# A change to a kernel

A Trainium2 kernel in Tile for eight cores. Each change is traced through the code before it is run; then its result is given, and at the end why.

## The inputs

From the reference program:

~~~python
D_MODEL = 1024
BATCH = 1
SEQ = 256
DEPTH = 2
ATTN_HEADS = 8
ATTN_HEAD_DIM = 64
ATTN_WIDTH = ATTN_HEADS * ATTN_HEAD_DIM
MOBA_BLOCK = 256
MOBA_TOPK = 3
Q_CHUNK = 16
SGU_GROUPS = 8
SGU_WIDTH = 512
SGU_GROUP_DIM = SGU_WIDTH // SGU_GROUPS
SGU_CHUNK = 128
SSM_WIDTH = 512
SSM_GROUP_DIM = 16
SSM_GROUPS = SSM_WIDTH // SSM_GROUP_DIM
SSM_STATE = 64
N_BRANCHES = 3
OFF_K = ATTN_WIDTH
OFF_V = 2 * ATTN_WIDTH
OFF_SGU = 3 * ATTN_WIDTH
OFF_SSM = OFF_SGU + 2 * SGU_WIDTH
OFF_GATE = OFF_SSM + SSM_WIDTH
IN_COLS = OFF_GATE + N_BRANCHES * D_MODEL
D_FF_DENSE = 2816
N_EXPERTS = 8
TOP_K = 2
D_FF_EXPERT = 3584
N_DENSE = (DEPTH + 1) // 2
N_MOE = DEPTH // 2
DN_ALPHA = (2.0 * DEPTH) ** 0.25
DN_BETA = (8.0 * DEPTH) ** -0.25
LN_EPS = 1e-5
kernel_name = 'hybrid_moba_sgu_s5_moe_deepnorm'
~~~

The reference program's inputs, by name, type and shape, before any split over the cores:

~~~text
x: bfloat16 [1, 256, 1024]
w_in: bfloat16 [2, 1024, 6144]
gate_bias: bfloat16 [2, 3, 1024]
sgu_ws: bfloat16 [2, 8, 128, 128]
sgu_bias: bfloat16 [2, 8, 128]
sgu_ln_g: bfloat16 [2, 8, 64]
sgu_ln_b: bfloat16 [2, 8, 64]
ssm_lam_re: bfloat16 [2, 32, 64]
ssm_lam_im: bfloat16 [2, 32, 64]
ssm_log_dt: bfloat16 [2, 32]
ssm_b_re: bfloat16 [2, 32, 64, 16]
ssm_b_im: bfloat16 [2, 32, 64, 16]
ssm_c_re: bfloat16 [2, 32, 16, 64]
ssm_c_im: bfloat16 [2, 32, 16, 64]
ssm_d: bfloat16 [2, 512]
ssm_w_glu: bfloat16 [2, 512, 512]
ssm_b_glu: bfloat16 [2, 512]
p_attn: bfloat16 [2, 512, 1024]
p_sgu: bfloat16 [2, 512, 1024]
p_ssm: bfloat16 [2, 512, 1024]
w_out: bfloat16 [2, 1024, 1024]
ln1_g: bfloat16 [2, 1024]
ln1_b: bfloat16 [2, 1024]
ffn_w_gate: bfloat16 [1, 1024, 2816]
ffn_w_up: bfloat16 [1, 1024, 2816]
ffn_w_down: bfloat16 [1, 2816, 1024]
moe_router: bfloat16 [1, 1024, 8]
moe_router_bias: bfloat16 [1, 8]
moe_w_gate: bfloat16 [1, 8, 1024, 3584]
moe_w_up: bfloat16 [1, 8, 1024, 3584]
moe_w_down: bfloat16 [1, 8, 3584, 1024]
ln2_g: bfloat16 [2, 1024]
ln2_b: bfloat16 [2, 1024]
~~~

## The kernel

This version passes the check below. Parts that the changes do not touch are left out, as marked.

~~~python
import math
import numpy as np
import ml_dtypes
from concourse import mybir
import concourse.bass as bass
BF = mybir.dt.bfloat16
F32 = mybir.dt.float32
U32 = mybir.dt.uint32
I32 = mybir.dt.int32
AF = mybir.ActivationFunctionType
ALU = mybir.AluOpType
AX = mybir.AxisListType
G8 = [list(range(8))]
ALPHA = 4.0 ** 0.25
EPS = 1e-5
NEG = -1.0e30
MAGIC = 12582912.0
NRING = 16
NP = 9
def input_shard_spec():
    ax = ("core_a", "core_b", "hbm")
    return {
# ... lines 23 to 60 left out
def kernel(tc, ins, outs):
    nc = tc.nc
    out = outs[0]
    V, S, T, P, D = nc.vector, nc.scalar, nc.tensor, nc.gpsimd, nc.sync
# ... lines 65 to 69 left out
    with ExitStack() as es:
# ... lines 71 to 74 left out
        def pst(name, dt=F32, shape=None):
            return ps.tile(shape or [128, 512], dt, name=name, tag="b")
        warm = cst.tile([128, 2], F32, name="warm")
        V.memset(warm[:, 0:1], 0.0)
        epsc = cst.tile([128, 1], F32, name="epsc")
        V.memset(epsc[:], EPS)
        x_rows = [act.tile([128, 1024], BF, name="x_rows", tag=f"A4{a}") for a in range(2)]
        for a in range(2):
            D.dma_start(out=x_rows[a][:], in_=ins["x"][0, 128 * a:128 * a + 128, :])
        lre = cst.tile([128, 4], BF, name="lre")
        lim = cst.tile([128, 4], BF, name="lim")
        ldt = cst.tile([128, 4], BF, name="ldt")
        cf = cst.tile([128, NP + 72], F32, name="cf")
        identt = cst.tile([128, 128], BF, name="identt")
        with nc.allow_non_contiguous_dma("small parameter loads"):
# ... lines 90 to 95 left out
            P.dma_start(out=lre[:], in_=ins["ssm_lam_re"][:, :, :].rearrange("l (h g) p -> (g p) (l h)", g=2))
        ident = identt[:]
        S.activation(warm[:, 1:2], warm[:, 0:1], AF.Exp)
        nval, iota8 = cf[:, 0:NP + 64], cf[:, NP + 64:NP + 72]
        pid = D.partition_id()
        cbr = cst.tile([128, 640], BF, name="cbr")
        causal, tril, ustrict, ones, iota1 = (cbr[:, 128 * k:128 * k + 128] for k in range(5))
        b_re = cst.tile([128, 4, 16], BF, name="b_re")
        b_im = cst.tile([128, 4, 16], BF, name="b_im")
        cn = cst.tile([64, 2, 128], BF, name="cn")
        dsk = cst.tile([128, 2], BF, name="dsk")
        with nc.allow_non_contiguous_dma("small parameter loads"):
            P.dma_start(out=b_re[:], in_=ins["ssm_b_re"][:, :, :, :].rearrange("l (h g) p i -> (g p) (l h) i", g=2))
            P.dma_start(out=b_im[:], in_=ins["ssm_b_im"][:, :, :, :].rearrange("l (h g) p i -> (g p) (l h) i", g=2))
            for ri, nm in enumerate(("ssm_c_re", "ssm_c_im")):
                for q in range(4):
                    P.dma_start(out=cn[16 * q:16 * q + 16, ri, :].rearrange("i (g p) -> i g p", g=2),
                                in_=ins[nm][q // 2, 2 * (q % 2):2 * (q % 2) + 2].rearrange("g i p -> i g p"))
        gate_on = [None]
        def dma(out, in_):
            ld = D.dma_start(out=out, in_=in_)
            if gate_on[0] is not None:
                tc.add_manual_dep(ld.ins, gate_on[0], mybir.DependencyInfo(mybir.DependencyClass.Sync, mybir.DependencyReason.DATA), reason="send first")
        def load_wqkv(l):
            t = ring.tile([128, 4096], BF, name="wa", tag="rg")
            w = t[:, 0:3072].rearrange("p (k a c) -> p k a c", k=8, a=6)
            src = ins["w_in"][l].rearrange("(k p) (a r c) -> p k a r c", p=128, r=8, c=64)
            for a in (5, 0, 1, 3, 2, 4):
                if l == 0 and a == 3:
                    dma(cbr[:], cb_d[:, 128:768])
                dma(w[:, :, a, :], src[:, :, a, bass.ds(pid, 1), :].rearrange("p k r c -> p k (r c)"))
            return w, t[:, 3072:4096]
        def load_wgate(l):
            t = ring.tile([128, 4096], BF, name="wb", tag="rg")
            w = t[:, 0:3072].rearrange("p (k b c) -> p k b c", k=8, b=3)
            src = ins["w_in"][l, :, 3072:].rearrange("(k p) (b r c) -> p k b r c", p=128, r=8, c=128)
            for b in range(3):
                dma(w[:, :, b, :], src[:, :, b, bass.ds(pid, 1), :].rearrange("p k r c -> p k (r c)"))
            return w
        def load_tail(l, wo):
            t = ring.tile([128, 4096], BF, name="wc", tag="rg")
            glu = t[:, 0:2048].rearrange("p (a n) -> p a n", a=4)
            pp = t[:, 2048:3584].rearrange("p (b a n) -> p b a n", b=3, a=4)
            for b, nm in ((1, "p_sgu"), (0, "p_attn")):
                dma(pp[:, b], ins[nm][l].rearrange("(p a) n -> p a n", a=4))
            dma(glu, ins["ssm_w_glu"][l].rearrange("(p a) n -> p a n", a=4))
            dma(pp[:, 2], ins["p_ssm"][l].rearrange("(p a) n -> p a n", a=4))
            dma(wo, ins["w_out"][l])
            return glu, pp, wo
        wqkv0, wo0 = load_wqkv(0)
        with nc.allow_non_contiguous_dma("small parameter loads"):
            wsr = act.tile([128, 2, 128], BF, name="wsr")
            P.dma_start(out=wsr[:], in_=ins["sgu_ws"][:, 0].rearrange("l t s -> t l s"))
            sbias = cst.tile([1, 2, 128], BF, name="sbias")
            P.dma_start(out=sbias[:], in_=ins["sgu_bias"][:, 0, :].rearrange("l t -> (l t)").rearrange("(o l t) -> o l t", o=1, l=2))
            slng = cst.tile([128, 2, 64], BF, name="slng")
            P.dma_start(out=slng[:], in_=ins["sgu_ln_g"][:, 0, :].partition_broadcast(128))
            slnb = cst.tile([128, 2, 64], BF, name="slnb")
            P.dma_start(out=slnb[:], in_=ins["sgu_ln_b"][:, 0, :].partition_broadcast(128))
            for g2 in range(2):
                P.dma_start(out=dsk[64 * g2:64 * g2 + 64, :], in_=ins["ssm_d"][:, :].rearrange("l c -> c l"))
            wgate0 = load_wgate(0)
            gbr = cst.tile([14, 128], BF, name="gbr")
# ... lines 159 to 161 left out
            lnr = cst.tile([64, 128], BF, name="lnr")
            for v, nm in enumerate(("ln1_g", "ln1_b", "ln2_g", "ln2_b")):
                D.dma_start(out=lnr[16 * v:16 * v + 16, :], in_=ins[nm][:, :].rearrange("l (k p) -> (l k) p", p=128))
            xo = act.tile([32, 1024], BF, name="xo", tag="xo")
            D.dma_start(out=xo[:], in_=ins["x"][0].rearrange("(r t) d -> r t d", t=32)[bass.ds(pid, 1), :, :].rearrange("r t d -> (r t) d"))
            oh = cst.tile([128, 8], F32, name="oh")
            D.dma_start(out=oh[:], in_=eye_d[bass.ds(pid, 1), :].rearrange("o e -> (o e)").partition_broadcast(128))
        onesm = cst.tile([128, 128], F32, name="onesm")
# ... lines 170 to 172 left out
        with nc.allow_non_contiguous_dma("small parameter loads"):
            rtb = cst.tile([128, 8, 8], BF, name="rtb")
            D.dma_start(out=rtb[:], in_=ins["moe_router"][0].rearrange("(k p) e -> p k e", p=128))
            rbias = cst.tile([1, 8], BF, name="rbias")
# ... lines 177 to 181 left out
        def load_gu(dst_list, src):
            t = ring.tile([128, 4096], BF, name="rg", tag="rg")
            t = t[:].rearrange("p (k f) -> p k f", k=8)
            dma(t, src)
            dst_list.append(t)
        def load_d(dst_list, src):
            t = ring.tile([128, 4096], BF, name="rd", tag="rg")
            t = t[:].rearrange("p (f d) -> p f d", f=4)
            dma(t, src)
            dst_list.append(t)
        def q_ffn_gu():
            for lst, nm in ((fgl, "ffn_w_gate"), (ful, "ffn_w_up")):
                t = ring.tile([128, 4096], BF, name="fg", tag="rg")
                t = t[:, 0:2816].rearrange("p (k f) -> p k f", k=8)
                dma(t, ins[nm][0].rearrange("(k p) f -> p k f", p=128))
                lst.append(t)
        def q_ffn_d():
            t = ring.tile([128, 4096], BF, name="fd", tag="rg")
            t = t[:, 0:3072].rearrange("p (k f) -> p k f", k=3)
            dma(t[:, 0:2, :], ins["ffn_w_down"][0, 0:256].rearrange("(k p) d -> p k d", p=128))
            dma(t[0:96, 2, :], ins["ffn_w_down"][0, 256:352])
            fdl.append(t)
        fgl, ful, fdl, w1, htl = [], [], [], {}, []
        def q_w1a():
            w1["qkv"], w1["wo"] = load_wqkv(1)
        def q_w1b():
            w1["gate"] = load_wgate(1)
        def q_w1c():
            w1["tail"] = load_tail(1, w1["wo"])
        def q_ht():
            t = ring.tile([128, 4096], BF, name="hT", tag="rg")
            htl.append(t[:, 0:3584].rearrange("p (f s) -> p f s", f=28))
        moe = []
        for c in range(7):
            moe.append(lambda c=c: load_gu(wgs, gsrc[:, :, 512 * c:512 * c + 512]))
            moe.append(lambda c=c: load_gu(wus, usrc[:, :, 512 * c:512 * c + 512]))
        for c in range(7):
            moe.append(lambda c=c: load_d(wds, dsrc[c]))
        moe.insert(14, q_ht)
        windows = {
            "Y0": [q_ffn_gu, q_ffn_d], "R0": [q_w1a], "X1": [q_w1b, q_w1c], "RF": moe[0:2], "X2": moe[2:6],
            "Y1": moe[6:8], "R1": moe[8:10], "X3": moe[10:],
        }
        def window(key):
            gate_on[0] = cc.last_trigger.ins.name
            for f in windows[key]:
                f()
            gate_on[0] = None
        def ex(shape, name):
            return cst.tile(shape, BF, name=name)
        YA = [ex([128, 4, 256], "YA")] * 2
        YB = [ex([128, 4, 256], "YB")] * 2
        YC = [ex([128, 4, 2, 128], "YC")] * 2
        RE = [ex([128, 8, 128], f"RE{h}") for h in range(2)]
        REq = [ex([128, 8, 64], f"REq{h}") for h in range(2)]
        XA = [ex([128, 4, 256], f"XA{h}") for h in range(2)]
        XB = [ex([128, 4, 256], f"XB{h}") for h in range(2)]
        CW = ex([128, 2, 8], "CW")
        rows = lambda t: t[:].rearrange("p k f -> p (k f)").rearrange("p (a d) -> p a d", a=2)
        X1, X2 = XA, XB
        X3, XO = [rows(t) for t in XB], [rows(t) for t in XA]
        shared = [t[:] for t in (YA[0], YB[0], YC[0], RE[0], RE[1], REq[0], REq[1], XA[0], XA[1], XB[0], XB[1], CW)]
        cc = es.enter_context(tc.collective(replica_groups=G8, shared_outs=shared, sems=24))
        sem_it = iter(cc.sems)
        def gather(dst, srcs_dsts, pattern, **kw):
            sem = next(sem_it)
            n = 0
            for d_ap, s_ap in srcs_dsts:
                n += cc.remote_dma_broadcast_einops(d_ap, s_ap, remote_sem=sem, repeat=pattern, **kw)
            cc.wait_inc(sem, n, acquire=[dst])
        def alltoall(dst, src):
            sem = next(sem_it)
            n = cc.remote_dma_broadcast_einops(dst, src, remote_sem=sem, rearrange="R p S f -> S p R f")
            cc.wait_inc(sem, n, acquire=[dst])
        xT0 = X2
        for a in range(2):
            for h in range(2):
                pt = pst("ptx", BF, [128, 4, 128])
                for k in range(4):
                    T.transpose(pt[:, k, :], x_rows[a][:, 128 * (4 * h + k):128 * (4 * h + k) + 128], ident)
                (V.tensor_copy if h == 0 else S.copy)(xT0[h][:, :, 128 * a:128 * a + 128], pt[:])
        res = act.tile([128, 8, 32], F32, name="nres", bufs=2)
        def own_residual():
            pto = pst("pto", BF, [128, 8, 32])
            for k in range(8):
                T.transpose(pto[:, k, :], xo[:, 128 * k:128 * k + 128], ident[0:32, 0:32])
            V.tensor_copy(res[:], pto[:])
        So = cst.tile([128, 2, 3, 5, 64], BF, name="So")
        ZT = cst.tile([128, 2, 2, 2, 128], BF, name="ZT")
        Kst = cst.tile([128, 256], BF, name="Kst")
        dec = cst.tile([128, 2, 2, 64], F32, name="dec")
        V.memset(So[:], 0.0)
        V.memset(Kst[64:128, 0:64], 0.0)
        def small(shape, name, dt=F32, tag=None):
            return act.tile(shape, dt, name=name, tag=tag or name)
        NV = NP + 64
        sn = cst.tile([128, 4, NV], F32, name="sn")
        cs = cst.tile([128, 4, NV], F32, name="cs")
        pre = small([128, 4, NP], "pre")
        pim = small([128, 4, NP], "pim")
        mg = small([128, 4, NP], "mg")
        bbr = small([128, 4, 16], "bbr")
        bbi = small([128, 4, 16], "bbi")
        dtv = small([128, 4], "dtv")
        S.activation(dtv[:], ldt[:], AF.Exp)
        def frac(dst, tmp, src):
            V.tensor_scalar(tmp, src, MAGIC, MAGIC, ALU.add, ALU.subtract)
            V.tensor_tensor(dst, src, tmp, ALU.subtract)
        def ssm_powers(l):
            L = slice(2 * l, 2 * l + 2)
            def s2(name):
                return small([128, 2], name)[:]
            def bc(ap, n):
                return ap.unsqueeze(2).to_broadcast([128, 2, n])
            limf, lref, are, aim, f1, rr, t1, t2, t3, t4, den, nr, qre, qim = (
                s2(n) for n in ("limf", "lref", "are", "aim", "f1", "rr", "t1", "t2", "t3", "t4", "den", "nr", "qre", "qim"))
            V.tensor_copy(limf, lim[:, L])
            V.tensor_mul(aim, limf, dtv[:, L])
            V.tensor_scalar(f1, aim, 1.0 / (2 * math.pi), None, ALU.mult)
            frac(f1, rr, f1)
            nvb = nval.unsqueeze(1).to_broadcast([128, 2, NV])
            ph = small([128, 2, NV], "ph", tag="u1")
            pr = small([128, 2, NV], "pr", tag="u2")
            V.tensor_tensor(ph[:], nvb, bc(f1, NV), ALU.mult)
            V.tensor_copy(lref, lre[:, L])
            frac(ph[:], pr[:], ph[:])
            V.tensor_mul(are, lref, dtv[:, L])
            V.tensor_tensor(mg[:, L], nvb[:, :, 0:NP], bc(are, NP), ALU.mult)
            S.activation(mg[:, L], mg[:, L], AF.Exp)
            sh = small([128, 2, NV], "sh", tag="u3")
            S.activation(sh[:], ph[:], AF.Sin, scale=math.pi)
            S.activation(sn[:, L], ph[:], AF.Sin, scale=2 * math.pi)
            V.tensor_mul(t1, lref, lref)
            V.tensor_mul(t2, limf, limf)
            V.tensor_add(den, t1, t2)
            V.reciprocal(den, den)
            V.tensor_mul(sh[:], sh[:], sh[:])
            V.tensor_scalar(cs[:, L], sh[:], -2.0, 1.0, ALU.mult, ALU.add)
            V.tensor_mul(pim[:, L], mg[:, L], sn[:, L, 0:NP])
            V.tensor_mul(pre[:, L], mg[:, L], cs[:, L, 0:NP])
            V.tensor_scalar(nr, pre[:, L, 5], -1.0, None, ALU.add)
            ni = pim[:, L, 5]
            V.tensor_mul(t2, ni, limf)
            V.tensor_mul(t3, ni, lref)
            V.tensor_mul(t1, nr, lref)
            V.tensor_mul(t4, nr, limf)
            V.tensor_add(t1, t1, t2)
            V.tensor_sub(t3, t3, t4)
            V.tensor_mul(qre, t1, den)
            V.tensor_mul(qim, t3, den)
            bt = small([128, 4, 2, 16], "bt", tag="bt")
            V.tensor_tensor(bt[:, 0], b_re[:, L], bc(qre, 16), ALU.mult)
            V.tensor_tensor(bt[:, 1], b_im[:, L], bc(qim, 16), ALU.mult)
            V.tensor_tensor(bt[:, 2], b_re[:, L], bc(qim, 16), ALU.mult)
            V.tensor_tensor(bt[:, 3], b_im[:, L], bc(qre, 16), ALU.mult)
            V.tensor_tensor(bbr[:, L], bt[:, 0], bt[:, 1], ALU.subtract)
            V.tensor_tensor(bbi[:, L], bt[:, 2], bt[:, 3], ALU.add)
        cT = small([128, 2, 4, 16], "cT")
        cTn = small([128, 4, 16], "cTn")
        dskf = small([128, 2], "dskf")
        def ssm_prep(l):
            Gz = act.tile([128, 2, 2, 4, 64], BF, name="Gz", tag="t2a")
            V.memset(Gz[:], 0.0)
            if l == 1:
                ssm_powers(l)
            L = slice(2 * l, 2 * l + 2)
            def prods(eng, ar, ai, lo, n):
                pw_ = act.tile([128, 4, 2, 5, 16], F32, name="pw_", tag="gts" if lo == 0 else "t2c")
                A = [a.unsqueeze(2).to_broadcast([128, 2, n, 16]) for a in (ar, ai)]
                B = [b[:, L, lo:lo + n].unsqueeze(3).to_broadcast([128, 2, n, 16]) for b in (pre, pim)]
                o = [pw_[:, j, :, 0:n, :] for j in range(4)]
                eng.tensor_tensor(o[0], A[0], B[0], ALU.mult)
                eng.tensor_tensor(o[1], A[1], B[1], ALU.mult)
                eng.tensor_tensor(o[2], A[0], B[1], ALU.mult)
                eng.tensor_tensor(o[3], A[1], B[0], ALU.mult)
                return o
            if l == 0:
                ptc = pst("ptc", BF, [128, 2, 64])
                for ri in range(2):
                    T.transpose(ptc[:, ri, :], cn[:, ri, :], ident[0:64, 0:64])
                S.copy(cT[:].rearrange("p r q i -> p r (q i)"), ptc[:])
                S.mul(cTn[:].rearrange("p q i -> p (q i)"), ptc[:, 1, :], -1.0)
                P.tensor_copy(dskf[:], dsk[:])
            o = prods(V, bbr[:, L, :], bbi[:, L, :], 0, 4)
            for h in range(2):
                for g2 in range(2):
                    sl, c0 = slice(64 * g2, 64 * g2 + 64), 16 * (2 * h + g2)
                    V.tensor_tensor(Gz[sl, h, 0, :, c0:c0 + 16], o[0][sl, h], o[1][sl, h], ALU.subtract)
                    V.tensor_tensor(Gz[sl, h, 1, :, c0:c0 + 16], o[2][sl, h], o[3][sl, h], ALU.add)
            for ri in range(2):
                P.tensor_copy(dec[:, ri, :, :], mg[:, L, 8:9].to_broadcast([128, 2, 64]))
            P.memset(dec[:].rearrange("p r h m -> p (r h) m")[:, :, 0:1], 0.0)
            o = prods(P, cT[:, 0, L, :], cTn[:, L, :], 4, 5)
            for h in range(2):
                for g2 in range(2):
                    sl, c0 = slice(64 * g2, 64 * g2 + 64), 16 * (2 * h + g2)
                    P.tensor_tensor(So[sl, h, 0, :, c0:c0 + 16], o[0][sl, h], o[1][sl, h], ALU.add)
                    P.tensor_tensor(So[sl, h, 2, :, c0:c0 + 16], o[3][sl, h], o[2][sl, h], ALU.subtract)
            V.tensor_scalar(So[:, :, 1].rearrange("p h r c -> p h (r c)"), So[:, :, 0].rearrange("p h r c -> p h (r c)"), -1.0, None, ALU.mult)
            return Gz
        def ssm_prep_inputs(l, Gz):
            for h in range(2):
                ptz = pst("ptz", BF, [128, 2, 2, 128])
                for ri in range(2):
                    for kk in range(2):
                        T.transpose(ptz[:, ri, kk, :], Gz[:, h, ri, 2 * kk:2 * kk + 2, :].rearrange("p r c -> p (r c)"), ident)
                if h == 0:
                    S.copy(ZT[:, h], ptz[:])
                else:
                    V.tensor_copy(ZT[:, h], ptz[:])
        def ssm_prep_intra(l, Gz):
            ptk = pst("ptk", F32, [128, 4, 64])
            for tau in range(4):
                first = True
                for h in range(2):
                    for ri in range(2):
                        for dup in range(2):
                            T.matmul(ptk[64 * dup:64 * dup + 64, tau, :], Gz[:, h, ri, 3 - tau, :], So[:, h, 2 * ri, 0, :],
                                     start=first, stop=(h == 1 and ri == 1))
                        first = False
            S.copy(Kst[0:64, :], ptk[0:64].rearrange("p t c -> p (t c)"))
            S.copy(Kst[64:128, 64:256], ptk[64:128, 0:3].rearrange("p t c -> p (t c)"))
            V.scalar_tensor_tensor(Kst[:, 0:128], ident, dskf[:, l:l + 1], Kst[:, 0:128], ALU.mult, ALU.add)
        wsT = cst.tile([128, 2, 128], BF, name="wsT")
        gbc = cst.tile([128, 14], F32, name="gbc")
        lnc = cst.tile([128, 64], F32, name="lnc")
        lnv = lnc[:].rearrange("p (v l k) -> p v l k", v=4, l=2)
        def small_prep():
            wsm = act.tile([128, 2, 128], BF, name="wsm", tag="wsm")
            P.tensor_tensor(wsm[:], wsr[:], tril.unsqueeze(1).to_broadcast([128, 2, 128]), ALU.mult)
            ptw = pst("ptw", BF, [128, 2, 128])
            for l in range(2):
                T.transpose(ptw[:, l, :], wsm[:, l, :], ident)
            S.copy(wsT[:], ptw[:])
            ptg = pst("ptg", BF, [128, 14])
            T.transpose(ptg[:], gbr[:], ident[0:14, 0:14])
            S.mul(gbc[:], ptg[:], 0.5)
            ptl = pst("ptl", BF, [128, 64])
            T.transpose(ptl[:], lnr[:], ident[0:64, 0:64])
            S.copy(lnc[:], ptl[:])
        def rsqrt(v, shape, tag):
            y = act.tile(shape, F32, name="y_" + tag)
            w = act.tile(shape, F32, name="w_" + tag)
            yi, vi = y[:].bitcast(I32), v.bitcast(I32)
            V.tensor_scalar(yi, vi, 1, None, ALU.arith_shift_right)
            V.tensor_scalar(yi, yi, -1.0, 1597463007.0, ALU.mult, ALU.add)
            for it in range(2):
                V.tensor_tensor(w[:], y[:], y[:], ALU.mult)
                V.scalar_tensor_tensor(w[:], w[:], -0.5, v, ALU.mult, ALU.mult)
                V.scalar_tensor_tensor(v if it == 1 else y[:], w[:], 1.5, y[:], ALU.add, ALU.mult)
        H = [slice(4 * h, 4 * h + 4) for h in range(2)]
        def layernorm(psums, resid, l, which, emit, after_sqrt=None):
            rs = act.tile([128, 2, 8, 32], F32, name="rs")
            s2 = act.tile([128, 2, 2, 32], F32, name="s2")
            pm = pst("pm", F32, [128, 2, 32])
            for h in range(2):
                V.scalar_tensor_tensor(rs[:, 0, H[h]], resid[:, H[h]], ALPHA, psums[h], ALU.mult, ALU.add)
                S.activation(rs[:, 1, H[h]], rs[:, 0, H[h]], AF.Square)
                V.tensor_reduce(s2[:, h, 0, :], rs[:, 0, H[h]].rearrange("p k t -> p t k"), AX.X, ALU.add)
            for h in range(2):
                V.tensor_reduce(s2[:, h, 1, :], rs[:, 1, H[h]].rearrange("p k t -> p t k"), AX.X, ALU.add)
                T.matmul(pm[:], onesm, s2[:, h], start=(h == 0), stop=(h == 1))
            st = act.tile([128, 3, 32], F32, name="st")
            mu, var, sd = (st[:, i, :] for i in range(3))
            bch = lambda v: [lnv[:, v, l, H[h]].unsqueeze(2).to_broadcast([128, 4, 32]) for h in range(2)]
            bct = lambda v: v.unsqueeze(1).to_broadcast([128, 4, 32])
            gcol, bcol = bch(2 * which), bch(2 * which + 1)
            xm = act.tile([128, 8, 32], F32, name="xm")
            V.tensor_copy(mu, pm[:, 0, :])
            V.scalar_tensor_tensor(var, mu, -1.0, mu, ALU.mult, ALU.mult)
            V.tensor_tensor(var, var, pm[:, 1, :], ALU.add)
            sq_ins = S.activation(sd, var, AF.Sqrt, bias=epsc[:])
            if after_sqrt is not None:
                S.activation(warm[:, 1:2], sd[:, 0:1], after_sqrt)
            for h in range(2):
                V.tensor_tensor(xm[:, H[h]], rs[:, 0, H[h]], bct(mu), ALU.subtract)
            V.reciprocal(sd, sd)
            for h in range(2):
                V.tensor_tensor(xm[:, H[h]], xm[:, H[h]], gcol[h], ALU.mult)
            for h in range(2):
                V.tensor_tensor(xm[:, H[h]], xm[:, H[h]], bct(sd), ALU.mult)
                emit(h, xm[:, H[h]], bcol[h])
            return sq_ins
        def reduce_partials(pieces):
            out_ = []
            for rcvs in pieces:
                pr_ = pst("prs", F32, [128, 128])
                o = 0
                for rcv in rcvs:
                    w = rcv.shape[2]
                    for r in range(8):
                        T.matmul(pr_[:, o:o + w], ident, rcv[:, r], start=(r == 0), stop=(r == 7))
                    o += w
                out_.append(pr_[:].rearrange("p (k t) -> p k t", t=32))
            return out_
        def after(b_, a_):
            tc.add_manual_dep(b_.ins, a_.ins.name, mybir.DependencyInfo(mybir.DependencyClass.NoSync, mybir.DependencyReason.DATA), reason="table order")
        def preload_sqrt(ev):
            sq = S.activation(warm[:, 1:2], warm[:, 0:1], AF.Sqrt)
            tc.add_manual_dep(sq.ins, ev.ins.name, mybir.DependencyInfo(mybir.DependencyClass.NoSync, mybir.DependencyReason.DATA), reason="table load")
        def send_partial(h, pw, scale=1.0):
            part = act.tile([128, 8, 4, 32], BF, name="part", tag=f"A4{h}")
            for j in range(2):
                dst = part[:, :, 2 * j:2 * j + 2, :]
                src = pw[j][:].rearrange("p k (s t) -> p s k t", t=32)
                if j == 0:
                    V.tensor_scalar(dst, src, scale, None, ALU.mult)
                else:
                    ev = S.mul(dst, src, scale)
            if h == 1:
                preload_sqrt(ev)
            alltoall(RE[h][:], part[:].rearrange("p s k t -> p s (k t)"))
        def mixer(l, xT, wqkv, wgate, tail):
            glu, pp, wo = tail
            def xr(k):
                return xT[k // 4][:, k % 4, :]
            p3 = pst("p3", F32, [128, 256])
            for k in range(8):
                T.matmul(p3[0:64, :], wqkv[:, k, 5, :], xr(k), start=(k == 0), stop=(k == 7))
                T.matmul(p3[64:128, :], wqkv[:, k, 5, :], xr(k), start=(k == 0), stop=(k == 7))
            su = act.tile([128, 2, 64], BF, name="su")
# ... lines 503 to 516 left out
            qk = act.tile([64, 2, 256], BF, name="qk")
            S.copy(qk[:, 0, :], p1[0:64, :])
            (S.copy if l == 0 else V.tensor_copy)(qk[:, 1, :], pk[:])
            psc = pst("psc", F32, [128, 384])
            T.matmul(psc[:, 0:128], qk[:, 0, 0:128], qk[:, 1, 0:128], start=True, stop=False)
            T.matmul(psc[:, 0:128], ident, causal, start=False, stop=True)
            T.matmul(psc[:, 128:384], qk[:, 0, 128:256], qk[:, 1, :], start=True, stop=False)
            T.matmul(psc[:, 256:384], ident, causal, start=False, stop=True)
            if l == 0:
                Gz = ssm_prep(0)
                ssm_prep_inputs(0, Gz)
            pg = pst("pg", F32, [128, 2, 2, 64])
            for ri in range(2):
                for h in range(2):
                    for kk in range(2):
                        T.matmul(pg[:, ri, h, :], ZT[:, h, ri, kk, :], su[:, kk, :], start=(kk == 0), stop=(kk == 1))
            gts = act.tile([128, 3, 256], F32, name="gts", tag="gts")
            pgts = {}
            def gate_mm(b):
                pgts[b] = pst("pgt", F32, [128, 256])
                for k in range(8):
                    T.matmul(pgts[b][:], wgate[:, k, b, :], xr(k), start=(k == 0), stop=(k == 7))
            def gate_tanh(b):
                S.activation(gts[:, b, :], pgts[b][:], AF.Tanh, bias=gbc[:, 3 * l + b:3 * l + b + 1], scale=0.5)
            gate_mm(0)
            gate_mm(2)
            if l == 1:
                gate_mm(1)
            mx = act.tile([128, 2], F32, name="mx")
            V.tensor_reduce(mx[:, 0:1], psc[:, 0:128], AX.X, ALU.max)
            V.tensor_reduce(mx[:, 1:2], psc[:, 128:384], AX.X, ALU.max)
            nm = act.tile([128, 2], F32, name="nm")
            V.tensor_scalar(nm[:], mx[:], -0.125, None, ALU.mult)
            pe = act.tile([128, 384], BF, name="pe")
            sm = act.tile([128, 2], F32, name="sm")
            S.activation(pe[:, 0:128], psc[:, 0:128], AF.Exp, bias=nm[:, 0:1], scale=0.125, accum_out=sm[:, 0:1])
            exp_ins = S.activation(pe[:, 128:384], psc[:, 128:384], AF.Exp, bias=nm[:, 1:2], scale=0.125, accum_out=sm[:, 1:2])
            V.reciprocal(sm[:], sm[:])
            pn = act.tile([128, 384], BF, name="pn")
            (S.mul if l == 0 else V.tensor_scalar_mul)(pn[:, 0:128], pe[:, 0:128], sm[:, 0:1])
            (S.mul if l == 0 else V.tensor_scalar_mul)(pn[:, 128:384], pe[:, 128:384], sm[:, 1:2])
            ctb = cs[:, 2 * l:2 * l + 2, NP:].unsqueeze(1).to_broadcast([128, 2, 2, 64])
            stb = sn[:, 2 * l:2 * l + 2, NP:].unsqueeze(1).to_broadcast([128, 2, 2, 64])
            ra = act.tile([128, 2, 2, 64], F32, name="ra", tag="u0")
            rb = act.tile([128, 2, 2, 64], F32, name="rb", tag="u1")
            V.tensor_tensor(ra[:], pg[:], ctb, ALU.mult)
            V.tensor_tensor(rb[:], pg[:], stb, ALU.mult)
            vv = act.tile([128, 2, 2, 64], F32, name="vv", tag="u2")
            V.tensor_tensor(vv[:, 0], ra[:, 0], rb[:, 1], ALU.add)
            V.tensor_tensor(vv[:, 1], ra[:, 1], rb[:, 0], ALU.subtract)
            zz = act.tile([128, 2, 2, 64], F32, name="zz", tag="u3")
            V.tensor_tensor_scan(zz[:].rearrange("p r h m -> p (r h m)"), dec[:].rearrange("p r h m -> p (r h m)"),
                                 vv[:].rearrange("p r h m -> p (r h m)"), 0.0, ALU.mult, ALU.add)
            za = act.tile([128, 2, 2, 64], BF, name="za")
            zb = act.tile([128, 2, 2, 64], BF, name="zb")
            V.tensor_tensor(za[:], zz[:], ctb, ALU.mult)
            V.tensor_tensor(zb[:], zz[:], stb, ALU.mult)
            if l == 0:
                ssm_prep_intra(0, Gz)
                small_prep()
            ub = act.tile([128, 256], BF, name="ub")
            gv = act.tile([128, 2, 64], F32, name="gv")
            for g_ins in (S.activation(gv[:], p2[:, :, 1, :], AF.Gelu_apprx_tanh),
                          S.activation(ub[64:128, :], p1[64:128, :], AF.Gelu_apprx_tanh)):
                after(g_ins, exp_ins)
            vat = act.tile([128, 2, 64], BF, name="vat")
            V.tensor_copy(vat[:], p2[:, :, 0, :])
            pat = "R (p a) f -> S (R p) a f"
            def att_out():
                ppt = pst("ppt", BF, [128, 3, 128])
                for j in range(3):
                    T.transpose(ppt[:, j, :], pn[:, 128 * j:128 * j + 128], ident)
                pT = act.tile([128, 3, 128], BF, name="pT")
                V.tensor_copy(pT[:], ppt[:])
# ... lines 591 to 594 left out
                yaT = act.tile([64, 256], BF, name="yaT")
                S.copy(yaT[:], pav[:])
                gather(YA[l][:], [(YA[l][:], yaT[:])], pat, sizes={"a": 4})
            def ssm_out():
                py = pst("py", F32, [128, 2, 64])
                for mm in range(2):
                    if mm == 0:
                        T.matmul(py[:, 0, :], Kst[:, 0:128], su[:, 0, :], start=True, stop=False)
                    else:
                        T.matmul(py[:, 1, :], Kst[:, 128:256], su[:, 0, :], start=True, stop=False)
                        T.matmul(py[:, 1, :], Kst[:, 0:128], su[:, 1, :], start=False, stop=False)
# ... lines 606 to 612 left out
                ycT = act.tile([128, 128], BF, name="ycT")
                S.activation(ycT[:], py[:].rearrange("p k m -> p (k m)"), AF.Gelu_apprx_tanh)
                gather(YC[l][:], [(YC[l][:, :, r, :], ycT[64 * r:64 * r + 64, :]) for r in range(2)], pat, sizes={"a": 4})
            for f_ in ((att_out, ssm_out) if l == 0 else (ssm_out, att_out)):
                f_()
            bst = act.tile([128, 2, 6], F32, name="bst")
            mv = act.tile([128, 2, 2], F32, name="mv")
            for a in range(2):
                V.bn_stats(bst[:, a, :], gv[:, a, :])
            for a in range(2):
                V.bn_aggr(mv[:, a, :], bst[:, a, :])
            vs = act.tile([128, 2], F32, name="vs")
            V.tensor_scalar(vs[:], mv[:, :, 1], EPS, None, ALU.add)
            rsqrt(vs[:], [128, 2], "n2")
            for a in range(2):
                V.tensor_scalar(gv[:, a, :], gv[:, a, :], mv[:, a, 0:1], vs[:, a:a + 1], ALU.subtract, ALU.mult)
            V.tensor_tensor(gv[:], gv[:], slng[:, l, :].unsqueeze(1).to_broadcast([128, 2, 64]), ALU.mult)
            vln = act.tile([128, 2, 64], BF, name="vln")
            V.tensor_tensor(vln[:], gv[:], slnb[:, l, :].unsqueeze(1).to_broadcast([128, 2, 64]), ALU.add)
            pmx = pst("pmx", F32, [128, 2, 128])
            for a in range(2):
                T.matmul(pmx[64:128, a, :], vln[:, a, :], wsT[:, l, :], start=True, stop=False)
                T.matmul(pmx[64:128, a, :], ones[0:1, 0:64], sbias[:, l, :], start=False, stop=True)
            ybT = act.tile([128, 256], BF, name="ybT")
# ... lines 637 to 641 left out
            for b in (0, 2, 1):
                gate_tanh(b)
            P.tensor_scalar(gts[:, 2, :], gts[:, 2, :], 1.0, None, ALU.add)
            if l == 0:
                own_residual()
            mm_ = act.tile([128, 2, 256], F32, name="mm_", tag="t2a")
            msum = act.tile([128, 256], F32, name="msum", tag="u0")
            def branch(b, Y):
                pab = pst("pab", F32, [128, 256])
                for a in range(4):
                    T.matmul(pab[:], pp[:, b, a, :], Y[:, a, :], start=(a == 0), stop=(a == 3))
                V.scalar_tensor_tensor(mm_[:, b, :], gts[:, b, :], 1.0, pab[:], ALU.add, ALU.mult)
            branch(0, YA[l])
            yg = act.tile([128, 4, 256], BF, name="yg", tag="t2b")
            tg = act.tile([128, 4, 256], BF, name="tg", tag="t2c")
# ... lines 657 to 663 left out
            for o in range(4):
                S.activation(tg[:, o, :], pzs[o][:], AF.Tanh, bias=gbc[:, 6 + 4 * l + o:7 + 4 * l + o], scale=0.5)
                V.scalar_tensor_tensor(yg[:, o, :], tg[:, o, :], 1.0, ycv[:, o, :], ALU.add, ALU.mult)
            branch(1, YB[l])
# ... lines 668 to 671 left out
            m3 = act.tile([128, 64, 2, 2], F32, name="m3", tag="u1")
            V.tensor_tensor(m3[:], gts[:, 2, :].rearrange("p (m k r) -> p m k r", k=2, r=2),
                            pc[:].rearrange("p r k m -> p m k r"), ALU.mult)
            mg_ = act.tile([128, 256], BF, name="mg_")
# ... lines 676 to 681 left out
            window(f"R{l}")
            return reduce_partials([[RE[0]], [RE[1]]])
        def finish_ln(psums, resid, l, which, dst):
            xb = act.tile([128, 8, 32], BF, name="xb")
            nres = act.tile([128, 8, 32], F32, name="nres", bufs=2)
            last = [None]
            def emit(h, xm, b):
                if l == 1:
                    V.tensor_tensor(nres[:, H[h]], xm, b, ALU.add)
                    V.tensor_copy(xb[:, H[h]], nres[:, H[h]])
                    return
                last[0] = V.tensor_tensor(xb[:, H[h]], xm, b, ALU.add)
                gather(dst[h][:], [(dst[h][:], xb[:, H[h]])], "R p k t -> S p k (R t)")
                P.tensor_tensor(nres[:, H[h]], xm, b, ALU.add)
            sq = layernorm(psums, resid, l, which, emit, AF.Tanh if l == 1 else (AF.Exp if which == 1 else None))
            return xb, nres, last[0], sq
        ssm_powers(0)
        pr0 = mixer(0, xT0, wqkv0, wgate0, tail0)
        xb, nres, xb_last, sqrt_last = finish_ln(pr0, res, 0, 0, X1)
        window("X1")
        fg, fu, fd = fgl[0], ful[0], fdl[0]
        res1 = nres
        with ExitStack() as order:
            for ins_ in (xb_last, cc.last_trigger, sqrt_last):
                order.enter_context(tc.issue_after(ins_.ins))
            Gz1 = ssm_prep(1)
        hh = act.tile([128, 3, 256], BF, name="hh", tag="t2b")
        for m in range(3):
            mw = 128 if m < 2 else 96
            pgu = pst("pgu", F32, [128, 2, 256])
            for i, w in enumerate((fg, fu)):
                for k in range(8):
                    T.matmul(pgu[0:mw, i, :], w[:, k, 128 * m:128 * m + mw], X1[k // 4][:, k % 4, :], start=(k == 0), stop=(k == 7))
            sg = act.tile([128, 256], F32, name="sg", tag=f"u{m}")
            S.activation(sg[0:mw], pgu[0:mw, 0, :], AF.Silu)
            V.tensor_tensor(hh[0:mw, m, :], sg[0:mw], pgu[0:mw, 1, :], ALU.mult)
        for h in range(2):
            pw = [pst("pw", F32, [128, 2, 256]) for _ in range(2)]
            for k in range(4):
                for m in range(3):
                    mw = 128 if m < 2 else 96
                    c0 = 512 * h + 128 * k
                    T.matmul(pw[k // 2][:, k % 2, :], fd[0:mw, m, c0:c0 + 128], hh[0:mw, m, :], start=(m == 0), stop=(m == 2))
            send_partial(h, pw)
        window("RF")
        ssm_prep_inputs(1, Gz1)
        ssm_prep_intra(1, Gz1)
        prf = reduce_partials([[RE[0]], [RE[1]]])
        xb, nres, _, _ = finish_ln(prf, res1, 0, 1, X2)
        window("X2")
        res2 = nres
        pr1 = mixer(1, X2, w1["qkv"], w1["gate"], w1["tail"])
        xb, nres, _, _ = finish_ln(pr1, res2, 1, 0, None)
        res3 = nres
        rtf = cst.tile([128, 8, 8], F32, name="rtf")
        P.tensor_copy(rtf[:], rtb[:])
        rbf = cst.tile([1, 8], F32, name="rbf")
        P.tensor_copy(rbf[:], rbias[:])
        onef = cst.tile([1, 32], F32, name="onef")
        P.memset(onef[:], 1.0)
        plg = pst("plg", F32, [32, 8])
        xr3 = [act.tile([32, 512], BF, name="xr3", tag=f"A2{hf}") for hf in range(2)]
        def rows_out(hf):
            ptr = pst("ptr", BF, [32, 4, 128])
            for k in range(4):
                T.transpose(ptr[:, k, :], xb[:, 4 * hf + k, :], ident)
            cp = S.copy(xr3[hf][:], ptr[:].rearrange("t k d -> t (k d)"))
            gather(X3[hf], [(X3[hf], xr3[hf][:])], "R (a p) f -> S (R p) a f", sizes={"a": 2})
            return cp
        rows_out(0)
        for k in range(8):
            T.matmul(plg[:], nres[:, k, :], rtf[:, k, :], start=(k == 0), stop=False)
        T.matmul(plg[:], onef[:], rbf[:], start=False, stop=True)
        lg = act.tile([32, 8], F32, name="lg")
        V.tensor_copy(lg[:], plg[:])
        mx8 = act.tile([32, 8], F32, name="mx8")
        V.max(mx8[:], lg[:])
        ix8 = act.tile([32, 8], U32, name="ix8")
        V.max_index(ix8[:], mx8[:], lg[:])
        ixf = act.tile([32, 8], F32, name="ixf")
        V.tensor_copy(ixf[:], ix8[:])
        wt = act.tile([32, 2], F32, name="wt")
        df = act.tile([32, 1], F32, name="df")
        V.tensor_tensor(df[:], mx8[:, 1:2], mx8[:, 0:1], ALU.subtract)
        tanh_ins = S.activation(df[:], df[:], AF.Tanh, scale=0.5)
        after(rows_out(1), tanh_ins)
        V.tensor_scalar(wt[:, 1:2], df[:], 0.5, 0.5, ALU.mult, ALU.add)
        V.tensor_scalar(wt[:, 0:1], df[:], -0.5, 0.5, ALU.mult, ALU.add)
        c1 = act.tile([32, 8], F32, name="c1")
        c2 = act.tile([32, 8], F32, name="c2")
        V.tensor_scalar(c1[:], iota8[0:32], ixf[:, 0:1], wt[:, 0:1], ALU.is_equal, ALU.mult)
        V.tensor_scalar(c2[:], iota8[0:32], ixf[:, 1:2], wt[:, 1:2], ALU.is_equal, ALU.mult)
        cwo = act.tile([32, 8], BF, name="cwo")
        V.tensor_tensor(cwo[:], c1[:], c2[:], ALU.add)
        gather(CW[:], [(CW[:], cwo[:])], "R (a p) f -> S (R p) a f", sizes={"a": 2})
        window("X3")
        hT = htl[0]
        cwp = act.tile([128, 2, 8], F32, name="cwp")
        V.tensor_tensor(cwp[:], CW[:], oh[:].unsqueeze(1).to_broadcast([128, 2, 8]), ALU.mult)
        cw = act.tile([128, 2], F32, name="cw")
        V.tensor_reduce(cw[:], cwp[:], AX.X, ALU.add)
        sel = act.tile([128, 4], BF, name="sel")
# ... lines 784 to 789 left out
        pos = act.tile([128, 2], F32, name="pos")
        V.scalar_tensor_tensor(pos[:], ppos[:], 1.0, sel[:, 0:2], ALU.add, ALU.mult)
        Pm = act.tile([128, 2, 128], BF, name="Pm")
        Pw = act.tile([128, 2, 128], BF, name="Pw")
# ... lines 794 to 797 left out
        xg = act.tile([128, 8, 128], BF, name="xg", tag="t2b")
        for q in range(4):
            pxg = pst("pxg", F32, [128, 2, 128])
            for k in range(2):
                kk = 2 * q + k
                for a in range(2):
                    T.matmul(pxg[:, k, :], X3[kk // 4][:, a, 128 * (kk % 4):128 * (kk % 4) + 128], Pm[:, a, :], start=(a == 0), stop=(a == 1))
            (S.copy if q % 2 else V.tensor_copy)(xg[:, 2 * q:2 * q + 2, :], pxg[:])
        PwT = act.tile([128, 2, 128], BF, name="PwT")
        ppw = pst("ppw", BF, [128, 2, 128])
        for a in range(2):
            T.transpose(ppw[:, a, :], Pw[:, a, :], ident)
        V.tensor_copy(PwT[:], ppw[:])
        pwr = PwT[:].rearrange("s a (r p) -> s r a p", p=16)
        for c in range(7):
# ... lines 813 to 819 left out
            sl = act.tile([128, 4, 128], F32, name="sl", tag=("t2a", "t2c")[c % 2])
# ... lines 821 to 823 left out
        yd = act.tile([128, 1024], BF, name="yd", tag="t2c")
        RQ = [RE[0], REq[0], REq[1]]
        for pc_, (k0, nk) in enumerate(((0, 4), (4, 2), (6, 2))):
# ... lines 827 to 831 left out
            part = act.tile([128, 8, nk, 32], BF, name="partE", tag=("A40", "A41", "u0")[pc_])
            n2 = nk // 2
            for j in range(2):
                pw = pst("pwe", F32, [128, n2, 256])
# ... lines 836 to 841 left out
        xb = act.tile([128, 8, 32], BF, name="xb")
        def emit_out(h, xm, b):
            V.tensor_tensor(xb[:, H[h]], xm, b, ALU.add)
            xrf = act.tile([32, 512], BF, name="xrf", tag=f"A2{h}")
            ptf = pst("ptf", BF, [32, 4, 128])
            for k in range(4):
                T.transpose(ptf[:, k, :], xb[:, 4 * h + k, :], ident)
            S.copy(xrf[:], ptf[:].rearrange("t k d -> t (k d)"))
            gather(XO[h], [(XO[h], xrf[:])], "R (p a) f -> S (R p) a f", sizes={"a": 2})
# ... lines 851 to 854 left out
~~~

## The check

Each version is built for the chip and then run in the instruction-level simulator with its race detector on. The run must end, and the outputs must be finite and agree with the reference within bounds. A version can fail by a data race, a semaphore race, a deadlock, NaN or inf, wrong values, a read of memory that it has not written, or a refusal by the build. The simulator fills memory that was never written with NaN and refuses most reads of bytes that still belong to an earlier tile. Tile gives a tile its slot at its first write; tiles of one tag take their slots in the order in which the code first writes them, while other ready work may be reordered; a deadlock over slots is found when the kernel is built. The race detector takes semaphore waits and drains, with what follows from them, as order. Queue order serves between TensorE's matmuls and transposes, except in the row-tile case below; on another engine it does not order a compute instruction's write after an earlier compute instruction's read, whatever the distance. It also counts as data races, when nothing orders them, two engines on one PSUM bank and 32-partition quadrant, reads included; two matmuls from different row tiles of one tiling mode into one bank and quadrant; and two Pool instructions in which different Q7 cores both read or both write the same 16 partitions, the cores being counted from each operand's start partition. A wait on an engine's compute instruction covers its earlier compute instructions. Most reads of SBUF or PSUM bytes last written under another tensor's name are refused, padding included.

## Change 1, to the kernel above

~~~diff
--- before.py
+++ after.py
@@ -219,8 +219,8 @@
             moe.append(lambda c=c: load_d(wds, dsrc[c]))
         moe.insert(14, q_ht)
         windows = {
-            "Y0": [q_ffn_gu, q_ffn_d], "R0": [q_w1a], "X1": [q_w1b, q_w1c], "RF": moe[0:2], "X2": moe[2:6],
-            "Y1": moe[6:8], "R1": moe[8:10], "X3": moe[10:],
+            "Y0": [q_ffn_gu, q_ffn_d], "R0": [q_w1a], "X1": [q_w1b, q_w1c], "RF": moe[0:2], "X2": moe[2:5],
+            "Y1": moe[5:7], "R1": moe[7:9], "X3": moe[9:],
         }
         def window(key):
             gate_on[0] = cc.last_trigger.ins.name
@@ -339,22 +339,35 @@
         cT = small([128, 2, 4, 16], "cT")
         cTn = small([128, 4, 16], "cTn")
         dskf = small([128, 2], "dskf")
+        def prods(l, eng, ar, ai, lo, n):
+            L = slice(2 * l, 2 * l + 2)
+            pw_ = act.tile([128, 4, 2, 5, 16], F32, name="pw_", tag="gts" if lo == 0 else "t2c")
+            A = [a.unsqueeze(2).to_broadcast([128, 2, n, 16]) for a in (ar, ai)]
+            B = [b[:, L, lo:lo + n].unsqueeze(3).to_broadcast([128, 2, n, 16]) for b in (pre, pim)]
+            o = [pw_[:, j, :, 0:n, :] for j in range(4)]
+            eng.tensor_tensor(o[0], A[0], B[0], ALU.mult)
+            eng.tensor_tensor(o[1], A[1], B[1], ALU.mult)
+            eng.tensor_tensor(o[2], A[0], B[1], ALU.mult)
+            eng.tensor_tensor(o[3], A[1], B[0], ALU.mult)
+            return o
         def ssm_prep(l):
             Gz = act.tile([128, 2, 2, 4, 64], BF, name="Gz", tag="t2a")
             V.memset(Gz[:], 0.0)
             if l == 1:
                 ssm_powers(l)
             L = slice(2 * l, 2 * l + 2)
-            def prods(eng, ar, ai, lo, n):
-                pw_ = act.tile([128, 4, 2, 5, 16], F32, name="pw_", tag="gts" if lo == 0 else "t2c")
-                A = [a.unsqueeze(2).to_broadcast([128, 2, n, 16]) for a in (ar, ai)]
-                B = [b[:, L, lo:lo + n].unsqueeze(3).to_broadcast([128, 2, n, 16]) for b in (pre, pim)]
-                o = [pw_[:, j, :, 0:n, :] for j in range(4)]
-                eng.tensor_tensor(o[0], A[0], B[0], ALU.mult)
-                eng.tensor_tensor(o[1], A[1], B[1], ALU.mult)
-                eng.tensor_tensor(o[2], A[0], B[1], ALU.mult)
-                eng.tensor_tensor(o[3], A[1], B[0], ALU.mult)
-                return o
+            o = prods(l, V, bbr[:, L, :], bbi[:, L, :], 0, 4)
+            for h in range(2):
+                for g2 in range(2):
+                    sl, c0 = slice(64 * g2, 64 * g2 + 64), 16 * (2 * h + g2)
+                    V.tensor_tensor(Gz[sl, h, 0, :, c0:c0 + 16], o[0][sl, h], o[1][sl, h], ALU.subtract)
+                    V.tensor_tensor(Gz[sl, h, 1, :, c0:c0 + 16], o[2][sl, h], o[3][sl, h], ALU.add)
+            for ri in range(2):
+                P.tensor_copy(dec[:, ri, :, :], mg[:, L, 8:9].to_broadcast([128, 2, 64]))
+            P.memset(dec[:].rearrange("p r h m -> p (r h) m")[:, :, 0:1], 0.0)
+            return Gz
+        def ssm_prep_out(l):
+            L = slice(2 * l, 2 * l + 2)
             if l == 0:
                 ptc = pst("ptc", BF, [128, 2, 64])
                 for ri in range(2):
@@ -362,23 +375,13 @@
                 S.copy(cT[:].rearrange("p r q i -> p r (q i)"), ptc[:])
                 S.mul(cTn[:].rearrange("p q i -> p (q i)"), ptc[:, 1, :], -1.0)
                 P.tensor_copy(dskf[:], dsk[:])
-            o = prods(V, bbr[:, L, :], bbi[:, L, :], 0, 4)
-            for h in range(2):
-                for g2 in range(2):
-                    sl, c0 = slice(64 * g2, 64 * g2 + 64), 16 * (2 * h + g2)
-                    V.tensor_tensor(Gz[sl, h, 0, :, c0:c0 + 16], o[0][sl, h], o[1][sl, h], ALU.subtract)
-                    V.tensor_tensor(Gz[sl, h, 1, :, c0:c0 + 16], o[2][sl, h], o[3][sl, h], ALU.add)
-            for ri in range(2):
-                P.tensor_copy(dec[:, ri, :, :], mg[:, L, 8:9].to_broadcast([128, 2, 64]))
-            P.memset(dec[:].rearrange("p r h m -> p (r h) m")[:, :, 0:1], 0.0)
-            o = prods(P, cT[:, 0, L, :], cTn[:, L, :], 4, 5)
+            o = prods(l, P, cT[:, 0, L, :], cTn[:, L, :], 4, 5)
             for h in range(2):
                 for g2 in range(2):
                     sl, c0 = slice(64 * g2, 64 * g2 + 64), 16 * (2 * h + g2)
                     P.tensor_tensor(So[sl, h, 0, :, c0:c0 + 16], o[0][sl, h], o[1][sl, h], ALU.add)
                     P.tensor_tensor(So[sl, h, 2, :, c0:c0 + 16], o[3][sl, h], o[2][sl, h], ALU.subtract)
             V.tensor_scalar(So[:, :, 1].rearrange("p h r c -> p h (r c)"), So[:, :, 0].rearrange("p h r c -> p h (r c)"), -1.0, None, ALU.mult)
-            return Gz
         def ssm_prep_inputs(l, Gz):
             for h in range(2):
                 ptz = pst("ptz", BF, [128, 2, 2, 128])
@@ -419,16 +422,16 @@
             ptl = pst("ptl", BF, [128, 64])
             T.transpose(ptl[:], lnr[:], ident[0:64, 0:64])
             S.copy(lnc[:], ptl[:])
-        def rsqrt(v, shape, tag):
+        def rsqrt(v, shape, tag, E):
             y = act.tile(shape, F32, name="y_" + tag)
             w = act.tile(shape, F32, name="w_" + tag)
             yi, vi = y[:].bitcast(I32), v.bitcast(I32)
             V.tensor_scalar(yi, vi, 1, None, ALU.arith_shift_right)
             V.tensor_scalar(yi, yi, -1.0, 1597463007.0, ALU.mult, ALU.add)
             for it in range(2):
-                V.tensor_tensor(w[:], y[:], y[:], ALU.mult)
-                V.scalar_tensor_tensor(w[:], w[:], -0.5, v, ALU.mult, ALU.mult)
-                V.scalar_tensor_tensor(v if it == 1 else y[:], w[:], 1.5, y[:], ALU.add, ALU.mult)
+                E.tensor_tensor(w[:], y[:], y[:], ALU.mult)
+                E.scalar_tensor_tensor(w[:], w[:], -0.5, v, ALU.mult, ALU.mult)
+                E.scalar_tensor_tensor(v if it == 1 else y[:], w[:], 1.5, y[:], ALU.add, ALU.mult)
         H = [slice(4 * h, 4 * h + 4) for h in range(2)]
         def layernorm(psums, resid, l, which, emit, after_sqrt=None):
             rs = act.tile([128, 2, 8, 32], F32, name="rs")
@@ -530,6 +533,8 @@
                 for h in range(2):
                     for kk in range(2):
                         T.matmul(pg[:, ri, h, :], ZT[:, h, ri, kk, :], su[:, kk, :], start=(kk == 0), stop=(kk == 1))
+            if l == 0:
+                ssm_prep_out(0)
             gts = act.tile([128, 3, 256], F32, name="gts", tag="gts")
             pgts = {}
             def gate_mm(b):
@@ -578,7 +583,8 @@
             gv = act.tile([128, 2, 64], F32, name="gv")
             for g_ins in (S.activation(gv[:], p2[:, :, 1, :], AF.Gelu_apprx_tanh),
                           S.activation(ub[64:128, :], p1[64:128, :], AF.Gelu_apprx_tanh)):
-                after(g_ins, exp_ins)
+                if l == 0:
+                    after(g_ins, exp_ins)
             vat = act.tile([128, 2, 64], BF, name="vat")
             V.tensor_copy(vat[:], p2[:, :, 0, :])
             pat = "R (p a) f -> S (R p) a f"
@@ -623,7 +629,7 @@
                 V.bn_aggr(mv[:, a, :], bst[:, a, :])
             vs = act.tile([128, 2], F32, name="vs")
             V.tensor_scalar(vs[:], mv[:, :, 1], EPS, None, ALU.add)
-            rsqrt(vs[:], [128, 2], "n2")
+            rsqrt(vs[:], [128, 2], "n2", P if l == 1 else V)
             for a in range(2):
                 V.tensor_scalar(gv[:, a, :], gv[:, a, :], mv[:, a, 0:1], vs[:, a:a + 1], ALU.subtract, ALU.mult)
             V.tensor_tensor(gv[:], gv[:], slng[:, l, :].unsqueeze(1).to_broadcast([128, 2, 64]), ALU.mult)
@@ -693,7 +699,7 @@
                 last[0] = V.tensor_tensor(xb[:, H[h]], xm, b, ALU.add)
                 gather(dst[h][:], [(dst[h][:], xb[:, H[h]])], "R p k t -> S p k (R t)")
                 P.tensor_tensor(nres[:, H[h]], xm, b, ALU.add)
-            sq = layernorm(psums, resid, l, which, emit, AF.Tanh if l == 1 else (AF.Exp if which == 1 else None))
+            sq = layernorm(psums, resid, l, which, emit, AF.Tanh if l == 1 else (AF.Gelu_apprx_tanh if which == 1 else None))
             return xb, nres, last[0], sq
         ssm_powers(0)
         pr0 = mixer(0, xT0, wqkv0, wgate0, tail0)
@@ -705,6 +711,7 @@
             for ins_ in (xb_last, cc.last_trigger, sqrt_last):
                 order.enter_context(tc.issue_after(ins_.ins))
             Gz1 = ssm_prep(1)
+            ssm_prep_out(1)
         hh = act.tile([128, 3, 256], BF, name="hh", tag="t2b")
         for m in range(3):
             mw = 128 if m < 2 else 96
~~~

### Trace

1. The hunks, in order.
 - `windows`: slices of `moe` for X2, Y1, R1 and X3; ring tag `rg`, the load gates.
 - `prods` moves out of `ssm_prep` and gains `l`; tags `gts` and `t2c`, tile `pw_`.
 - `ssm_prep` keeps `Gz`, the V products and `dec`; new `ssm_prep_out` holds `ptc` (PSUM tag `b`), `cT`, `cTn`, `dskf`, the P products and `So`.
 - `rsqrt` gains engine `E` for the three float ops; buffers `y_n2`, `w_n2`, `vs`.
 - `mixer`: `ssm_prep_out(0)` after the `pg` matmuls.
 - `after(g_ins, exp_ins)` only for l = 0.
 - The `rsqrt` call passes P for l = 1, V for l = 0.
 - `finish_ln`: the warm activation for l = 0, which = 1 becomes `Gelu_apprx_tanh`; writes `warm[:, 1:2]`.
 - `ssm_prep_out(1)` follows `ssm_prep(1)` under the same `issue_after` stack.

2. Windows. `moe` has 14 gate/up loads at 0..13, `q_ht` at 14 and `load_d` at 15..21, so 22 entries. Old cuts: 0:2, 2:6, 6:8, 8:10, 10:. New cuts: 0:2, 2:5, 5:7, 7:9, 9:. Is any entry dropped or doubled? Entry 5 moves X2 to Y1, entry 7 moves Y1 to R1, entry 9 moves R1 to X3; entries 2, 4, 6, 8 and 21 stay. Each index appears once, and the order of entries is the same.

3. Ring slots. Nine `rg` tiles precede `moe`: wa, wb, wc, two fg, one fd, then wa, wb, wc of layer 1. Entry 5 is the fifteenth tile, entry 7 the seventeenth, which with 16 buffers needs one release; layer 0's tiles are finished by R1. Entry 9 is the nineteenth, at X3, needing three releases, all from layer 0. Could the later position close a cycle? Each moved load is gated by a later trigger, `gate_on[0] = cc.last_trigger.ins.name`, and no trigger before X3 depends on an expert weight: the first reader of `wgs` or `wus` is the expert loop after `window("X3")`.

4. A total of first writes: 14 gate/up, 7 down and `hT` make 22 expert tiles against `NRING = 16`. `hT` is only claimed at its first write, in the expert loop, partly unprinted. Does the change alter that pressure? The sequence of first writes under `rg` is unchanged element for element, and at X3 every gate/up load is already queued ahead of the down loads in both versions. The ring's own pool line is unprinted, so the absolute margin cannot be formed; the demand at the loop is the same set of tiles with the same releases.

5. `prods` at outer scope. It uses `pre`, `pim`, `act`, and `L` recomputed from `l`. Both are defined above it. For l = 0, `L` is 0:2; for l = 1, 2:4. The calls pass `l` first: `prods(l, V, bbr[:, L, :], ...)` and `prods(l, P, cT[:, 0, L, :], ...)`. Shapes are [128, 2, n, 16] with n = 4 and 5; `pw_` still holds 5. Indices agree.

6. Layer 0, who writes before whom. `ssm_prep(0)` writes `Gz` from `bbr`, `bbi`, `pre`, `pim`, all from `ssm_powers(0)`, called before the mixer. `ssm_prep_inputs(0, Gz)` reads `Gz`, then `pg` reads `ZT`. Does anything read `So`, `cT` or `dskf` before `ssm_prep_out(0)` in code order? `ssm_prep_intra(0, Gz)` reads `So` and `dskf`, after the scan. `ssm_out` (partly left out) is called later still. The read of `So[:, h, 2 * ri, 0, :]` follows both Pool writes of index 0 and 2, and index 1 comes from the V scaling.

7. Tags at layer 0. `gts`: `pw_` (lo = 0) is last read by V in `Gz`, then the tile `gts` is first written by `gate_tanh`. `t2c`: the Pool `pw_` comes before `tg`. Both successions match the old code. `Gz` on `t2a` is last read in `ssm_prep_intra`, before `mm_`.

8. PSUM. Old order after `psc`: ptc, ptz, ptz, pg, pgt, pgt. New order: ptz, ptz, pg, ptc, pgt, pgt. At `ptc`, the long-lived tiles are p1, p2 (read later by the Gelus and `vat`), psc and pg, so four, with ptc fifth and two pgt making seven. Can ptc be stuck? Its release needs `S.copy` to `cT` and `S.mul` to `cTn`, which need only two transposes of `cn`; nothing in pgt or psc feeds them. Old ptc beside two ptz and p1, p2, psc was six. Both stay within eight banks.

9. Layer 1. `ssm_prep(1)` then `ssm_prep_out(1)` emit the V products, `Gz`, `dec`, the P products, `So`, in exactly the old order, since the `ptc` block is l = 0 only. Both calls sit inside the `with ExitStack() as order` block, so the extra edges cover the same instructions.

10. Pool neighbours at layer 0. `dskf` now follows the `dec` ops. `dec`, `mg`, `dsk`, `cT` operands start at partition 0 with 128 rows, while the `So` halves start at 0 or 64 as before. The existing `So` halves are disjoint in partitions.

11. `rsqrt` on P. The shift and integer step stay on V. P gets `tensor_tensor` and `scalar_tensor_tensor` on SBUF fp32 tiles [128, 2], immediates -0.5 and 1.5, no PSUM operand. Is the op legal on that engine? The Trainium skill does not list it for GpSimd either way; it says elementwise work there is slower, and forbids PSUM, which is absent. This stays a residual risk.

12. Ordering of that chain. V writes `y`, P reads it: a cross-engine edge through tracked tiles. P then writes `w`, reads it, writes `y`, and finally writes `v`, that is `vs`, which V reads as `vs[:, a:a + 1]`. The Trainium skill warns that consecutive Pool instructions are no barrier between Q7 cores; here every operand starts at partition 0, so core k touches rows 16k..16k+15 throughout, and Tile adds its waits for dependences on tracked tiles. The `bitcast` views keep the same tensor, so V's integer writes are seen. Values: two Newton steps of the same arithmetic, the first step's `y` update before the second.

13. Removed `after` at layer 1. It was a NoSync order edge for table grouping. Do the Gelus lose a data order? They read p2 and p1, whose matmuls are tracked producers, and write `gv` and `ub`, unrelated to `exp_ins`. `vat` on V reads p2 too; same-bank accesses by two engines within one tensor are serialised by Tile. Moving a Gelu ahead of an Exp costs only a table switch, because each activation gets its load.

14. Warm activation. `S.activation(warm[:, 1:2], sd[:, 0:1], Gelu_apprx_tanh)` reads `sd` after Sqrt, finite and non-negative, before `V.reciprocal(sd, sd)`, a tracked write after read. The function is already used by the mixer, and later `warm` users read column 0 only.

15. Weighing. No fault follows from the windows, the split or the relaxed Gelu order. The riskiest new access is P's in-place chain on `w`, `y` and `vs`, closed by `V.tensor_scalar(yi, yi, ...)` before and `vs[:, a:a + 1]` after as tracked dependences, with all operands starting at partition 0. The only open point is acceptance of `scalar_tensor_tensor` on Pool. The version is expected to pass.

Verdict before the run: it passes the check (chance of passing: 83 in 100).

### Result

The version was refused by the build.

~~~text
ValueError: I-1276: Engine Pool is invalid for TensorScalarPtr instruction. Must be DVE. A scalar_tensor_tensor runs only on the Vector engine (DVE), and the compiler refuses the program. Use nc.vector.scalar_tensor_tensor
~~~

## Trying a fix

The build stops with I-1276: engine Pool is invalid for the TensorScalarPtr instruction, because `scalar_tensor_tensor` runs only on DVE. The change passes `P if l == 1 else V` to `rsqrt`, so at layer 1 both `E.scalar_tensor_tensor` lines reach Pool, twice each over the two steps. Step 11 left exactly this legality open. The preceding `E.tensor_tensor` is a form that the kernel already issues on Pool. A repair has to compute `w * -0.5 * v` and `(w + 1.5) * y` there with legal instructions. Plain products and one immediate multiply-add do so and keep the chain on Pool; returning it to V would undo the move. No other printed `scalar_tensor_tensor` goes to P.

~~~diff
--- before.py
+++ after.py
@@ -431,6 +431,11 @@
             for it in range(2):
                 E.tensor_tensor(w[:], y[:], y[:], ALU.mult)
-                E.scalar_tensor_tensor(w[:], w[:], -0.5, v, ALU.mult, ALU.mult)
-                E.scalar_tensor_tensor(v if it == 1 else y[:], w[:], 1.5, y[:], ALU.add, ALU.mult)
+                if E is P:
+                    E.tensor_tensor(w[:], w[:], v, ALU.mult)
+                    E.tensor_scalar(w[:], w[:], -0.5, 1.5, ALU.mult, ALU.add)
+                    E.tensor_tensor(v if it == 1 else y[:], w[:], y[:], ALU.mult)
+                else:
+                    E.scalar_tensor_tensor(w[:], w[:], -0.5, v, ALU.mult, ALU.mult)
+                    E.scalar_tensor_tensor(v if it == 1 else y[:], w[:], 1.5, y[:], ALU.add, ALU.mult)
         H = [slice(4 * h, 4 * h + 4) for h in range(2)]
         def layernorm(psums, resid, l, which, emit, after_sqrt=None):
~~~

Pool then gets only `tensor_tensor` and an immediate `tensor_scalar`, kinds that the passing kernel already issues there, though with one immediate. The values are the same Newton steps, with four Pool operations per step and no new tile. All operands start at partition 0, so no two cores share partitions. The refusal could have hidden a fault in the moved `ptc` or the relaxed Gelu order, but the trace's counts there hold, so a pass is likely. Chance of passing: 86 in 100.

The patched version passed the check.

The run confirms that the build accepts the patched version and that the check passes; it was not run on a chip. The patch cures the fault for the check: the refused instruction no longer goes to Pool. It keeps layer 1's float steps there and layer 0's on V, and adds one Pool operation per iteration. The run does not prove the other hunks one by one. No other printed place needs mending.

## Why change 1 failed

The rule that decides the case comes from the message: a `scalar_tensor_tensor` runs only on the Vector engine, whatever its shapes, immediates or memory. It therefore holds before any question of order or values arises. In the kernel before the change both lines in `rsqrt` were `V.scalar_tensor_tensor`, and that engine prefix kept them legal in both layers; after the change only layer 0 still gets V.

On a chip. The build refuses this version, so no program exists and nothing reaches a chip.

The trace in hindsight. Step 11 reached the deciding instruction, asked "Is the op legal on that engine?" and left the question as "a residual risk". Step 15 again named it "the only open point", yet forecast a pass, in effect assuming that the operation would be accepted.

The printed code gave a hint, though not the rule: every `scalar_tensor_tensor` printed before the change is issued on V, while the compute instructions printed on Pool are `tensor_tensor`, `tensor_scalar`, `tensor_copy` and `memset`. That does not prove that Pool is excluded; someone who knows the build's engine rule could decide it from the call alone. The pass of the patched version bears out the trace's view that the layer 1 chain could run on Pool in order, once its instructions were legal there.

To carry over. When a change makes the engine of an existing helper a parameter, check every instruction in that helper against the new engine; here `scalar_tensor_tensor` on Pool is refused, while `tensor_tensor` and `tensor_scalar` were accepted in its place.
